# A change to a kernel

A Trainium2 kernel in raw Bass. Each change is traced through the code before it is run; then its result is given, and at the end why.

## The inputs

From the reference program:

~~~python
D_MODEL = 1024
BATCH = 1
SEQ = 512
DEPTH = 1
RWKV_HEAD = 64
RWKV_WIDTH = D_MODEL
RWKV_HEADS = RWKV_WIDTH // RWKV_HEAD
DECAY_LORA = 64
ICLR_LORA = 64
VALUE_LORA = 32
GATE_LORA = 128
RWKV_GN_EPS = 64e-5
MAMBA_EXPAND = 2
MAMBA_INNER = MAMBA_EXPAND * D_MODEL
MAMBA_HEAD = 64
MAMBA_HEADS = MAMBA_INNER // MAMBA_HEAD
MAMBA_GROUPS = 4
MAMBA_STATE = 128
MAMBA_CONV = 4
SSD_CHUNK = 128
MAMBA_XBC = MAMBA_INNER + 2 * MAMBA_GROUPS * MAMBA_STATE
RWKV_COLS = 3 * RWKV_WIDTH + DECAY_LORA + ICLR_LORA + GATE_LORA
MAMBA_COLS = MAMBA_INNER + MAMBA_XBC + MAMBA_HEADS
GATE_COLS = 2 * D_MODEL
IN_COLS = RWKV_COLS + MAMBA_COLS + GATE_COLS
N_EXPERT_GROUPS = 4
EXPERTS_PER_GROUP = 8
N_EXPERTS = N_EXPERT_GROUPS * EXPERTS_PER_GROUP
TOP_K_INNER = 2
EXPERT_FF = D_MODEL // 2
EXPERT_BLOCK = 256
NORM_EPS = 1e-6
kernel_name = 'hybrid_rwkv7_mamba2_hmoe_block'
~~~

The reference program's inputs, by name, type and shape:

~~~text
x: float32 [1, 512, 1024]
norm1_g: float32 [1, 1024]
w_in: float32 [1, 1024, 10528]
mu_rwkv: float32 [1, 3328]
w0: float32 [1, 1024]
w_decay2: float32 [1, 64, 1024]
a0: float32 [1, 1024]
w_iclr2: float32 [1, 64, 1024]
w_gate2: float32 [1, 128, 1024]
k_k: float32 [1, 1024]
k_a: float32 [1, 1024]
r_k: float32 [1, 16, 64]
lnx_g: float32 [1, 1024]
lnx_b: float32 [1, 1024]
w_rwkv_o: float32 [1, 1024, 1024]
w_v1: float32 [0, 1024, 32]
mu_v: float32 [0, 32]
v0: float32 [0, 1024]
w_v2: float32 [0, 32, 1024]
conv_w: float32 [1, 4, 3072]
conv_b: float32 [1, 3072]
dt_bias: float32 [1, 32]
a_log: float32 [1, 32]
d_skip: float32 [1, 32]
mnorm_g: float32 [1, 2048]
w_mamba_o: float32 [1, 2048, 1024]
w_out: float32 [1, 1024, 1024]
norm2_g: float32 [1, 1024]
w_rg: float32 [1, 1024, 4]
b_rg: float32 [1, 4]
w_re: float32 [1, 1024, 32]
b_re: float32 [1, 32]
w_e1: float32 [1, 32, 1024, 512]
w_e3: float32 [1, 32, 1024, 512]
w_e2: float32 [1, 32, 512, 1024]
final_g: float32 [1024]
~~~

## The kernel

This version passes the check below. Parts that the changes do not touch are left out, as marked.

~~~python
import concourse.bass as bass
from concourse import mybir
from contextlib import ExitStack
F32 = mybir.dt.float32
I32 = mybir.dt.int32
ALU = mybir.AluOpType
ACT = mybir.ActivationFunctionType
AX = mybir.AxisListType
P = 128
D_MODEL = 1024
SEQ = 512
TILES = SEQ // P
KT = D_MODEL // P
RWKV_HEAD = 64
PAIRS = D_MODEL // P
# ... lines 16 to 18 left out
GROUPS = 4
HEADS_PER_GROUP = 8
MAMBA_HEADS = GROUPS * HEADS_PER_GROUP
# ... lines 22 to 26 left out
C_COL = B_COL + GROUPS * P
DT_COL = C_COL + GROUPS * P
GATE_COL = DT_COL + MAMBA_HEADS
N_GROUPS = 4
N_EXPERTS = 32
# ... lines 32 to 38 stand in the diff
LEVELS = 6
def hybrid_block_kernel(nc, a, out):
    ctx = ExitStack()
    with ctx:
        def sem(name):
            return ctx.enter_context(nc.semaphore(name))
        def sb(name, cols):
            return ctx.enter_context(nc.sbuf_tensor(name, [P, cols], F32))
        hT_t = sb("hT", KT * SEQ)
        ygT_t = sb("ygT", PAIRS * SEQ)
        ymT_t = sb("ymT", 16 * SEQ)
# ... lines 50 to 52 left out
        hT = hT_t[:, :].rearrange("p (k t) -> p k t", k=KT)
        ygT = ygT_t[:, :].rearrange("p (k t) -> p k t", k=PAIRS)
        ymT = ymT_t[:, :].rearrange("p (k t) -> p k t", k=16)
# ... lines 56 to 64 left out
        ident, head_ones, ones = kc(P), kc(P), kc(P)
# ... lines 66 to 76 left out
        oprm = kc(8)
        dt_tok = kc(TILES * MAMBA_HEADS)
        acs_tok = kc(TILES * MAMBA_HEADS)
        s_small = kc(64)
# ... lines 81 to 85 left out
        bk = [b[:, :] for b in bank]
        acs_d = nc.dram_tensor("acs_d", [MAMBA_HEADS, SEQ], F32, kind="Internal").ap()
        xs_d = nc.dram_tensor("xs_d", [XS_ROWS, D_MODEL], F32, kind="Internal").ap()
# ... lines 89 to 100 left out
        idx_i = ctx.enter_context(nc.sbuf_tensor("idx_i", [P, 2 * (P + 1)], I32))
# ... lines 102 to 134 left out
        xbcT = kb2(6 * SEQ).rearrange("p (m t) -> p m t", m=6)
        b_tk = kb2(SEQ)
        xdt = kb2(TILES * 512).rearrange("p (j n) -> p j n", j=TILES)
        xe = [kb2(512) for _ in range(2)]
        m_sb = [kb2(1024).rearrange("p (h t) -> p h t", h=8) for _ in range(2)]
        c_sb = [kb2(1024).rearrange("p (h t) -> p h t", h=8) for _ in range(2)]
        acs_bc = kb2(8 * SEQ).rearrange("p (h t) -> p h t", h=8)
        e_bc = kb2(8 * SEQ).rearrange("p (h t) -> p h t", h=8)
        state = [kb2(512) for _ in range(2)]
        s_dec = kb2(512)
# ... lines 145 to 149 left out
        SLOT = 12288
        w1_sb = [arena[:, s_ * SLOT:s_ * SLOT + 4096].rearrange("p (k n) -> p k n", k=KT) for s_ in range(2)]
        w3_sb = [arena[:, s_ * SLOT + 4096:s_ * SLOT + 8192].rearrange("p (k n) -> p k n", k=KT) for s_ in range(2)]
        w2_sb = [arena[:, s_ * SLOT + 8192:s_ * SLOT + 12288].rearrange("p (k n) -> p k n", k=FT) for s_ in range(2)]
# ... lines 154 to 159 stand in the diff
        t_b = [mg(SEQ), mg(SEQ)]
        x1_tok = ygT_t[:, :].rearrange("p (t d) -> p t d", t=TILES)
# ... lines 162 to 169 left out
        k8 = taker(ring_t)
        lg = k8(TILES * 36).rearrange("p (t n) -> p t n", t=TILES)
        g_l = lg[:, :, 0:4]
        e_l = lg[:, :, 4:36]
        rt = [k8(TILES * 32).rearrange("p (t n) -> p t n", t=TILES) for _ in range(7)]
        gs = [k8(TILES * 4).rearrange("p (t n) -> p t n", t=TILES) for _ in range(3)]
        sm = [k8(TILES) for _ in range(12)]
# ... lines 177 to 188 stand in the diff
        xs_sb = [k7(D_MODEL)[0:BLOCK] for _ in range(2)]
        xgT = k7(KT * BLOCK).rearrange("p (k s) -> p k s", k=KT)
        silu_hi = k7(EXPERT_FF)[BLOCK:2 * BLOCK]
        hid = k7(EXPERT_FF)[0:BLOCK]
        hidT = k7(FT * BLOCK).rearrange("p (k s) -> p k s", k=FT)
# ... lines 194 to 213 left out
        (pool_step, z_ready, taps_act, taps_done, xbc_ready, acs_bc_in, e_bc_ready, bt_tr) = (
            sem(n) for n in "pool_step z_ready taps_act taps_done xbc_ready acs_bc_in e_bc_ready bt_tr".split())
        (bt_tok_ready, xt_tr, xdt_ready, cprm_ready, d_ready, m_exp, m_ready, cb_mm) = (
            sem(n) for n in "bt_tok_ready xt_tr xdt_ready cprm_ready d_ready m_exp m_ready cb_mm".split())
        (c_ready, ym_mm, st_mm, te_in, te_ready, xe_ready, st_ready, yskip_ready) = (
            sem(n) for n in "c_ready ym_mm st_mm te_in te_ready xe_ready st_ready yskip_ready".split())
        (yg_ready, ysq_ready, gn_mm, gn_ready, act_group, dve_group, sig_ready, merged_ready) = (
# ... lines 221 to 228 stand in the diff
            sem(n) for n in "silu_ready hid_ready hid_tr hidT_ready y2_mm ycopy_a ycopy_b yst0".split())
        (yst1, yg_in0, yg_in1, experts_done, ysum, final_ready, out_stored) = (
            sem(n) for n in "yst1 yg_in0 yg_in1 experts_done ysum final_ready out_stored".split())
        w_loaded = [sem(f"w_loaded{i}") for i in range(5)]
        slot_done = [sem(f"slot_done{i}") for i in range(5)]
        def chain(eng, step, base):
            count = [0]
            def link(ins):
                ins.then_inc(step, 1)
                count[0] += 1
                eng.wait_ge(step, base + count[0])
# ... lines 240 to 244 left out
        BASE_PAIR = [1, 1, 0, 0, 0]
        BASE_GROUP = [BASE_PAIR[i] + (PAIRS if i < 3 else 0) for i in range(5)]
# ... lines 247 to 258 left out
        E_W1, E_W3, E_W2 = a["w_e1"][0], a["w_e3"][0], a["w_e2"][0]
        block = ctx.enter_context(nc.Block())
        @block.sync
        def _(sp):
            for t in range(TILES):
                sp.dma_start(x_tok[:, t, :], a["x"][0, t * P:(t + 1) * P, :]).then_inc(x_in, 16)
            def row(dst, src, n):
                sp.dma_start(dst[0:n, :], src.rearrange("(n m) -> n m", m=P)).then_inc(rows_in, 16)
# ... lines 267 to 296 left out
            sp.wait_ge(act_pair, PAIRS)
            sp.wait_ge(pe_pair, PAIRS)
# ... lines 299 to 330 stand in the diff
                sp.dma_start(x1_tok[:, t, :], a["x"][0, t * P:(t + 1) * P, :]).then_inc(x_in, 16)
            sp.dma_start(g2_bc, a["norm2_g"].broadcast_to([P, D_MODEL])).then_inc(router_in, 16)
            sp.dma_start(gf_bc, a["final_g"].unsqueeze(0).broadcast_to([P, D_MODEL])).then_inc(router_in, 16)
            sp.dma_start(wr_sb[:, :, 0:4], a["w_rg"][0].rearrange("(k p) m -> p k m", p=P)).then_inc(router_in, 16)
# ... lines 335 to 357 stand in the diff
            sp.wait_ge(out_stored, 16 * TILES)
        @block.gpsimd
        def _(pool):
# ... lines 361 to 402 left out
            def group(g):
                for j in range(TILES):
                    if j > 0:
                        if j == 1:
                            pool.wait_ge(e_bc_ready, g + 1)
                            pool.wait_ge(xbc_ready, g * 6 + 6)
                        if j == 3:
                            pool.wait_ge(ym_mm, g * 4 + 2)
                        nc.gpsimd.tensor_tensor(
                            c_sb[j % 2], e_bc[:, :, j * P:(j + 1) * P],
                            xbcT[:, 5, j * P:(j + 1) * P].unsqueeze(1).broadcast_to([P, 8, P]), ALU.mult
                        ).then_inc(c_ready, 1)
                for j in range(TILES):
                    if j == 0:
                        pool.wait_ge(z_ready, g * 4 + 4)
                    pool.wait_ge(yskip_ready, g * 4 + j + 1)
                    nc.gpsimd.tensor_tensor(y_g[:, :, j * P:(j + 1) * P],
                                            y_m4[j % 2], zs[:, :, j * P:(j + 1) * P], ALU.mult
                                            ).then_inc(yg_ready, 1)
# ... lines 422 to 432 stand in the diff
                    nc.gpsimd.indirect_dma_start(
# ... lines 434 to 454 stand in the diff
                for k in range(2):
                    if t > 0:
                        pool.wait_ge(ysum, 2 * (t - 1) + k + 1)
                    nc.gpsimd.indirect_dma_start(
                        out=y_rows[k], out_offset=None, in_=xs_d,
# ... lines 460 to 464 left out
        def _(act):
# ... lines 466 to 543 left out
            with act.Fori(0, PAIRS) as c:
                pair(c)
                act.wait_ge(dve_pair, c + 1)
                act.wait_ge(bm_ready, c * 7 + 7)
# ... lines 548 to 555 stand in the diff
                                         bias=cprm[:, 5 * t + 4:5 * t + 5]).then_inc(taps_act, 1)
                    if t > 0:
                        act.wait_ge(taps_done, g * 6 + t)
# ... lines 559 to 564 stand in the diff
                        nc.scalar.activation(b_tk, bk[6], ACT.Copy).then_inc(bt_tok_ready, 1)
                    wait_group(act, 6 + m, g)
                    nc.scalar.activation(zs[:, m, :], bk[(6 + m) % 4], ACT.Silu).then_inc(z_ready, 1)
                for j in range(TILES):
                    act.wait_ge(te_in, g * 4 + j + 1)
                    nc.scalar.activation(te[j % 2], te[j % 2], ACT.Exp).then_inc(te_ready, 1)
                    act.wait_ge(d_ready, g * 4 + j + 1)
                    nc.scalar.activation(m_sb[j % 2], m_sb[j % 2], ACT.Exp).then_inc(m_exp, 1)
                act.wait_ge(yg_ready, g * 4 + 4)
                act.wait_ge(dve_done_e, g + 1)
                nc.scalar.activation(ysq2, y_g.rearrange("p m t -> p (m t)"), ACT.Square).then_inc(ysq_ready, 1)
                act.wait_ge(gn_ready, g + 1)
# ... lines 577 to 585 stand in the diff
                        act.wait_ge(merged_ready, jj * 2 + u - 1)
# ... lines 587 to 599 left out
            for t in range(TILES):
                for h in range(2):
                    act.wait_ge(norm_tr, 2 * TILES + 2 * t + h + 1)
                    nc.scalar.activation(h2T[:, 4 * h:4 * h + 4, t * P:(t + 1) * P],
                                         bk[h].rearrange("p (k t) -> p k t", k=4), ACT.Copy).then_inc(h2T_ready, 1)
            act.wait_ge(r_exp_in, 1)
# ... lines 606 to 631 stand in the diff
                act.wait_ge(ms_ready, t + 3)
                nc.scalar.activation(sm[1][:, t:t + 1], sm[1][:, t:t + 1], ACT.Sqrt).then_inc(rms_ready, 1)
        @block.vector
        def _(dve):
# ... lines 636 to 718 left out
            def pair(c):
# ... lines 720 to 766 left out
                for j in range(TILES):
# ... lines 768 to 777 left out
                    for h in range(2):
# ... lines 779 to 781 left out
                        if j == 0:
                            ins = V.tensor_scalar(dst, bk[5][q, q], f, None, ALU.mult)
                        else:
                            ins = V.scalar_tensor_tensor(dst, bk[5][q, q], f, fs[q, q], ALU.mult, ALU.add)
# ... lines 786 to 810 left out
            def group(g):
# ... lines 812 to 814 left out
                for t in range(6):
# ... lines 816 to 818 left out
                    for k in range(1, TAPS):
                        x = xbcT[:, t, k:SEQ]
                        ins = V.scalar_tensor_tensor(x, bk[t % 4][:, 0:SEQ - k], cprm[:, 5 * t + 3 - k:5 * t + 4 - k], x,
# ... lines 822 to 824 left out
                        else:
                            ins.then_inc(taps_done, 1)
                for j in range(TILES):
                    dve.wait_ge(xt_tr, g * 4 + j + 1)
                    V.tensor_tensor(xdt[:, j, :].rearrange("p (h n) -> p h n", h=8), bk[4 + j % 2].rearrange("p (h n) -> p h n", h=8),
# ... lines 830 to 836 stand in the diff
                        dve.wait_ge(ym_mm, g * 4 + j - 1)
                    V.tensor_tensor(te[j % 2], acs_bc[:, :, j * P + P - 1], at, ALU.subtract).then_inc(te_in, 1)
                    link(V.tensor_tensor(m_sb[j % 2], acs_bc[:, :, tj], at.unsqueeze(2).broadcast_to([P, 8, P]), ALU.subtract))
                    V.tensor_tensor(m_sb[j % 2], m_sb[j % 2], neg_tri.unsqueeze(1).broadcast_to([P, 8, P]), ALU.add
                                    ).then_inc(d_ready, 1)
                    if j < TILES - 1:
                        dve.wait_ge(te_ready, g * 4 + j + 1)
                        dve.wait_ge(xdt_ready, g * 4 + j + 1)
                        if j == 2:
                            dve.wait_ge(st_mm, g * 3 + 1)
                        V.tensor_tensor(xe[j % 2].rearrange("p (h n) -> p h n", h=8), xdt[:, j, :].rearrange("p (h n) -> p h n", h=8),
                                        te[j % 2].unsqueeze(2).broadcast_to([P, 8, RWKV_HEAD]), ALU.mult).then_inc(xe_ready, 1)
                    dve.wait_ge(m_exp, g * 4 + j + 1)
# ... lines 850 to 867 stand in the diff
                    if j >= 2:
# ... lines 869 to 877 stand in the diff
                dve.wait_ge(act_group, g + 1)
                link(V.reciprocal(rstd2, rstd2))
                for m in range(4):
                    ins = V.scalar_tensor_tensor(ymT_t[:, bass.ds(g * 4 * SEQ + m * SEQ, SEQ)], y_g[:, m, :], oprm[:, m:m + 1], rstd2,
                                                 ALU.mult, ALU.mult)
                ins.then_inc(dve_group, 1)
                assert link.count[0] == GROUP_STEPS
# ... lines 885 to 893 stand in the diff
                    n = jj * 2 + u
# ... lines 895 to 915 left out
            lk(V.tensor_copy(pri, idx_i[:, 0:32]))
# ... lines 917 to 924 stand in the diff
            for t in range(TILES):
                lk(V.tensor_tensor(lg[:, t, :], bk[4][:, t * 36:(t + 1) * 36], br_bc, ALU.add))
            lk(V.tensor_reduce(sm[2], g_l, AX.X, ALU.max))
            lk(V.tensor_tensor(gs[0], g_l, bc(sm[2], 4), ALU.is_equal))
            V.tensor_tensor(gs[1], g_l, bc(sm[2], 4), ALU.subtract).then_inc(r_exp_in, 1)
# ... lines 930 to 936 left out
            for k in range(2):
# ... lines 938 to 943 left out
                if k == 0:
                    lk(V.tensor_scalar(rt[3], oh, -3.0 * BIG, None, ALU.mult))
                    lk(V.tensor_tensor(rt[0], rt[0], rt[3], ALU.add))
            V.tensor_tensor(rt[3], rt[1], rt[2], ALU.add).then_inc(sel_ready, 1)
            V.tensor_tensor(sm[5], sm[7], sm[6], ALU.subtract).then_inc(r_exp_in, 1)
# ... lines 949 to 970 stand in the diff
            lk(V.tensor_scalar(sm[9], sm[5], 1.0, None, ALU.add))
# ... lines 972 to 980 stand in the diff
                    w = i * 2 + u
                    dve.wait_ge(silu_ready, w + 1)
                    V.tensor_tensor(hid, silu_hi, bk[2 * u + 1][BLOCK:P, :], ALU.mult).then_inc(hid_ready, 1)
                    if not first:
                        dve.wait_ge(YST[u], i * 16)
# ... lines 986 to 996 stand in the diff
                for k in range(2):
# ... lines 998 to 1007 left out
        def _(pe):
            T = nc.tensor
            def mm(dst, lhsT, rhs, start, stop):
                return T.matmul(dst, lhsT, rhs, start=start, stop=stop, skip_group_check=True)
            def project(dst, slot, src, uses, m=P):
                pe.wait_ge(w_loaded[slot], uses)
                for k in range(KT):
                    last = mm(dst, ring[slot][:, k, 0:m], src[:, k, :], k == 0, k == KT - 1)
                last.then_inc(slot_done[slot], 1)
# ... lines 1017 to 1042 left out
            def pair(c, more):
# ... lines 1044 to 1110 left out
                for j in range(TILES):
                    tj = slice(j * P, (j + 1) * P)
# ... lines 1113 to 1145 left out
            for i in range(3):
                project(bk[i], i, hT, (1 + BASE_PAIR[i]) * 16)
            with pe.Fori(0, PAIRS - 1) as c:
                pair(c, True)
                pe.wait_ge(dve_pair, c + 1)
# ... lines 1151 to 1163 stand in the diff
                    last = T.transpose(bk[6][:, tj], xbcT[:, 4, tj], ident)
                last.then_inc(bt_tr, 1)
                for j in range(TILES):
                    tj = slice(j * P, (j + 1) * P)
                    if j >= 2:
                        pe.wait_ge(xdt_ready, g * 4 + j - 1)
                    for m in range(4):
# ... lines 1171 to 1190 stand in the diff
                        pe.wait_ge(st_ready, g * 3 + j)
                    if j >= 2:
                        pe.wait_ge(yskip_ready, g * 4 + j - 1)
                    for h in range(8):
                        half, m = h % 2, h // 2
                        dst = bk[4 + j % 2][half * 64:half * 64 + 64, m * P:(m + 1) * P]
                        hs = slice(h * RWKV_HEAD, (h + 1) * RWKV_HEAD)
                        last = mm(dst, xdt[:, j, hs], m_sb[j % 2][:, h, :], m == 0, j == 0)
# ... lines 1199 to 1204 stand in the diff
                last.then_inc(gn_mm, 1)
# ... lines 1206 to 1216 stand in the diff
                        pe.wait_ge(merged_ready, jj * 2 + u - 1)
                    for s in range(5):
# ... lines 1219 to 1224 stand in the diff
            merge_products(0, True)
            with pe.Fori(1, KT // 2) as jj:
                merge_products(jj, False)
            pe.wait_ge(merged_ready, KT)
# ... lines 1229 to 1251 left out
            for t in range(TILES):
                o = bk[5][:, t * 32:(t + 1) * 32]
                mm(o, tri2[:, 0:P], rt[3][:, t, :], True, t == 0)
                for t2 in range(t):
                    mm(o, ones, rt[3][:, t2, :], False, t2 == t - 1)
# ... lines 1257 to 1286 stand in the diff
                    for k in range(FT):
# ... lines 1288 to 1296 stand in the diff
def kernel(**inputs):
    import numpy as np
# ... lines 1299 to 1309 left out
~~~

## The check

Each version is built for the chip and then run in the instruction-level simulator with its race detector on. The run must end, and the outputs must be finite and agree with the reference within bounds. A version can fail by a data race, a semaphore race, a deadlock, NaN or inf, wrong values, a read of memory that it has not written, or a refusal by the build. The simulator fills memory that was never written with NaN and refuses most reads of bytes that still belong to an earlier tile.

## Change 1, to the kernel above

~~~diff
--- before.py
+++ after.py
@@ -32,7 +32,8 @@
 EXPERT_FF = 512
 FT = EXPERT_FF // P
 BLOCK = 64
-MAX_BLOCKS = 2 * SEQ // BLOCK + N_EXPERTS
+MAX_EXTRA = 2 * SEQ // BLOCK
+MAX_BLOCKS = N_EXPERTS + MAX_EXTRA
 XS_ROWS = (MAX_BLOCKS + 2) * BLOCK
 KAPPA = 0.6065306597126334
 BIG = 1.0e30
@@ -154,6 +155,7 @@
         merged = arena[:, SLOT + 8192:SLOT + 12288].rearrange("p (k t) -> p k t", k=KT)
         w_out_sb = arena[:, SLOT:SLOT + 8192].rearrange("p (k n) -> p k n", k=KT)
         mg = taker(arena)
+        mg(8192)
         sg_a = [mg(SEQ), mg(SEQ)]
         sg_b = [mg(SEQ), mg(SEQ)]
         t_a = [mg(SEQ), mg(SEQ)]
@@ -177,12 +179,12 @@
         thr = k8(32 * 8).rearrange("p (n b) -> p n b", n=32)
         over = k8(32 * 8).rearrange("p (n b) -> p n b", n=32)
         pri = k8(32)
-        nblk, incl, row0 = k8(32), k8(32), k8(32)
+        extra, incl, away, home = k8(32), k8(32), k8(32), k8(32)
         ones32 = k8(32)
         r_f = [k8(TILES), k8(TILES)]
-        item_w = k8(MAX_BLOCKS)
+        item_w = k8(MAX_EXTRA)
         item_f = k8(MAX_BLOCKS + 2)
-        item_c = k8(MAX_BLOCKS * 32).rearrange("p (w n) -> p w n", w=MAX_BLOCKS)
+        item_c = k8(MAX_EXTRA * 32).rearrange("p (w n) -> p w n", w=MAX_EXTRA)
         r_i = ctx.enter_context(nc.sbuf_tensor("r_i", [P, 2 * TILES], I32))
         item_i = ctx.enter_context(nc.sbuf_tensor("item_i", [P, MAX_BLOCKS + 2], I32))
         k7 = taker(ymT_t)
@@ -221,8 +223,8 @@
             sem(n) for n in "yg_ready ysq_ready gn_mm gn_ready act_group dve_group sig_ready merged_ready".split())
         (w_out_in, router_in, out_mm, x1_done, h2_ready, h2T_ready, logit_mm, r_exp_in) = (
             sem(n) for n in "w_out_in router_in out_mm x1_done h2_ready h2T_ready logit_mm r_exp_in".split())
-        (r_exp, sel_ready, pos_mm, scattered, items_out, w1_in0, w1_in1, w3_in0) = (
-            sem(n) for n in "r_exp sel_ready pos_mm scattered items_out w1_in0 w1_in1 w3_in0".split())
+        (r_exp, sel_ready, pos_mm, scattered, rows_out, items_out, w1_in0, w1_in1, w3_in0) = (
+            sem(n) for n in "r_exp sel_ready pos_mm scattered rows_out items_out w1_in0 w1_in1 w3_in0".split())
         (w3_in1, w2_in0, w2_in1, xb_in0, xb_in1, xg_tr, xg_ready, h13_mm) = (
             sem(n) for n in "w3_in1 w2_in0 w2_in1 xb_in0 xb_in1 xg_tr xg_ready h13_mm".split())
         (silu_ready, hid_ready, hid_tr, hidT_ready, y2_mm, ycopy_a, ycopy_b, yst0) = (
@@ -299,32 +301,42 @@
             sp.wait_ge(bm_ready, PAIRS * 7)
             sp.wait_ge(acs_stored, 16)
             def load_group(g, first):
-                sp.dma_start(acs_bc, acs_d[bass.ds(g * HEADS_PER_GROUP, HEADS_PER_GROUP), :].unsqueeze(0)
-                             .broadcast_to([P, HEADS_PER_GROUP, SEQ])).then_inc(acs_bc_in, 16)
                 for t in range(10):
                     s = t % 5
                     if not first or t >= 5 or s < 3:
                         sp.wait_ge(slot_done[s], g * 2 + BASE_GROUP[s] + t // 5)
                     col, step = GROUP_COLS[t]
                     sp.dma_start(ring[s], w_cols(w_in, 0, g * step + col)).then_inc(w_loaded[s], 16)
+                    if t == 3:
+                        if not first:
+                            sp.wait_ge(m_exp, g * TILES)
+                        sp.dma_start(acs_bc, acs_d[bass.ds(g * HEADS_PER_GROUP, HEADS_PER_GROUP), :].unsqueeze(0)
+                                     .broadcast_to([P, HEADS_PER_GROUP, SEQ])).then_inc(acs_bc_in, 16)
             load_group(0, True)
             with sp.Fori(1, GROUPS) as g:
-                sp.wait_ge(yg_ready, g * TILES)
-                sp.wait_ge(dve_group, g)
-                sp.wait_ge(act_group, g)
                 load_group(g, False)
-            with sp.Fori(0, KT) as j:
+            def load_merge(j):
                 for s, (name, kt0, col) in enumerate(MERGE_MATS):
                     sp.wait_ge(slot_done[s], j + BASE_MERGE[s])
                     sp.dma_start(ring[s], w_cols(a[name][0], kt0, j * P + col)).then_inc(w_loaded[s], 16)
+            load_merge(0)
             sp.wait_ge(dve_group, GROUPS)
             sp.wait_ge(act_group, GROUPS)
             sp.wait_ge(yg_ready, GROUPS * TILES)
             sp.wait_ge(gn_mm, GROUPS)
+            with sp.Fori(1, KT) as j:
+                load_merge(j)
             for h in range(2):
                 sp.dma_start(w_out_sb[:, :, h * 512:(h + 1) * 512],
                              a["w_out"][0][:, h * 512:(h + 1) * 512].rearrange("(k p) m -> p k m", p=P)
                              ).then_inc(w_out_in, 16)
+            W1_IN, W3_IN, W2_IN = [w1_in0, w1_in1], [w3_in0, w3_in1], [w2_in0, w2_in1]
+            def load_w13(e, u):
+                sp.dma_start(w1_sb[u], E_W1[bass.ds(e, 1)].rearrange("o (p k) n -> p (o k) n", k=KT)).then_inc(W1_IN[u], 16)
+                sp.dma_start(w3_sb[u], E_W3[bass.ds(e, 1)].rearrange("o (p k) n -> p (o k) n", k=KT)).then_inc(W3_IN[u], 16)
+            def load_w2(e, u):
+                sp.dma_start(w2_sb[u], E_W2[bass.ds(e, 1)].rearrange("o (p k) n -> p (o k) n", k=FT)).then_inc(W2_IN[u], 16)
+            load_w13(0, 0)
             for s in range(5):
                 wait_merge(sp, s, KT - 1)
             for t in range(TILES):
@@ -335,23 +347,21 @@
             sp.dma_start(wr_sb[:, :, 4:36], a["w_re"][0].rearrange("(k p) m -> p k m", p=P)).then_inc(router_in, 16)
             sp.dma_start(br_bc[:, 0:4], a["b_rg"].broadcast_to([P, 4])).then_inc(router_in, 16)
             sp.dma_start(br_bc[:, 4:36], a["b_re"].broadcast_to([P, 32])).then_inc(router_in, 16)
-            sp.wait_ge(items_out, 2)
-            n_pairs = sp.value_load(item_i[0:1, MAX_BLOCKS:MAX_BLOCKS + 1], min_val=8, max_val=MAX_BLOCKS // 2)
-            W1_IN, W3_IN, W2_IN = [w1_in0, w1_in1], [w3_in0, w3_in1], [w2_in0, w2_in1]
-            def load_expert(w, u, first):
-                e = sp.value_load(item_i[0:1, bass.ds(w, 1)], min_val=0, max_val=N_EXPERTS - 1)
-                if not first:
+            sp.wait_ge(merged_ready, KT)
+            load_w2(0, 0)
+            sp.wait_ge(out_mm, 8)
+            load_w13(1, 1)
+            load_w2(1, 1)
+            sp.wait_ge(items_out, 1)
+            last_pair = sp.value_load(item_i[0:1, MAX_BLOCKS:MAX_BLOCKS + 1], min_val=N_EXPERTS // 2 - 1, max_val=MAX_BLOCKS // 2 - 1)
+            with sp.Fori(1, last_pair + 1) as i:
+                for u in range(2):
+                    w = i * 2 + u
+                    e = sp.value_load(item_i[0:1, bass.ds(w, 1)], min_val=0, max_val=N_EXPERTS - 1)
                     sp.wait_ge(h13_mm, w - 1)
-                sp.dma_start(w1_sb[u], E_W1[bass.ds(e, 1)].rearrange("o (p k) n -> p (o k) n", k=KT)).then_inc(W1_IN[u], 16)
-                sp.dma_start(w3_sb[u], E_W3[bass.ds(e, 1)].rearrange("o (p k) n -> p (o k) n", k=KT)).then_inc(W3_IN[u], 16)
-                if not first:
+                    load_w13(e, u)
                     sp.wait_ge(y2_mm, w - 1)
-                sp.dma_start(w2_sb[u], E_W2[bass.ds(e, 1)].rearrange("o (p k) n -> p (o k) n", k=FT)).then_inc(W2_IN[u], 16)
-            for u in range(2):
-                load_expert(u, u, True)
-            with sp.Fori(1, n_pairs) as i:
-                for u in range(2):
-                    load_expert(i * 2 + u, u, False)
+                    load_w2(e, u)
             for t in range(TILES):
                 sp.wait_ge(final_ready, t + 1)
                 sp.dma_start(out[0, t * P:(t + 1) * P, :], x1_tok[:, t, :]).then_inc(out_stored, 16)
@@ -422,11 +432,8 @@
             y_m4 = [y_m.rearrange("p (m t) -> p m t", m=4), y_m_b.rearrange("p (m t) -> p m t", m=4)]
             with pool.Fori(0, GROUPS) as g:
                 group(g)
-                pool.wait_ge(dve_group, g + 1)
-                pool.wait_ge(act_group, g + 1)
-                pool.wait_ge(gn_mm, g + 1)
             pool.wait_ge(xs_zeroed, 16 * (XS_ROWS // P))
-            pool.wait_ge(items_out, 1)
+            pool.wait_ge(rows_out, 2)
             pool.wait_ge(h2_ready, TILES)
             for k in range(2):
                 for t in range(TILES):
@@ -434,21 +441,27 @@
                         out=xs_d, out_offset=bass.IndirectOffsetOnAxis(ap=r_i[:, k * TILES + t:k * TILES + t + 1], axis=0),
                         in_=h2_tok[:, t, :], in_offset=None).then_inc(scattered, 16)
             pool.wait_ge(scattered, 16 * 2 * TILES)
-            pool.wait_ge(items_out, 2)
+            pool.wait_ge(items_out, 1)
             pool.wait_ge(h2T_ready, 2 * TILES)
             pool.wait_ge(logit_mm, TILES)
-            n_pairs = pool.value_load(item_i[0:1, MAX_BLOCKS:MAX_BLOCKS + 1], min_val=8, max_val=MAX_BLOCKS // 2)
+            last_pair = pool.value_load(item_i[0:1, MAX_BLOCKS:MAX_BLOCKS + 1], min_val=N_EXPERTS // 2 - 1, max_val=MAX_BLOCKS // 2 - 1)
             XB_IN, YST = [xb_in0, xb_in1], [yst0, yst1]
             pool.dma_start(xs_sb[0], xs_d[0:BLOCK, :]).then_inc(XB_IN[0], 16)
             pool.dma_start(xs_sb[1], xs_d[BLOCK:2 * BLOCK, :]).then_inc(XB_IN[1], 16)
-            with pool.Fori(0, n_pairs) as i:
+            pool.wait_ge(xg_tr, 1)
+            pool.dma_start(xs_sb[0], xs_d[2 * BLOCK:3 * BLOCK, :]).then_inc(XB_IN[0], 16)
+            def expert_pair(i, final):
                 for u in range(2):
                     w = i * 2 + u
-                    pool.wait_ge(xg_tr, w + 1)
-                    pool.dma_start(xs_sb[u], xs_d[bass.ds((w + 2) * BLOCK, BLOCK), :]).then_inc(XB_IN[u], 16)
+                    if not (final and u == 1):
+                        pool.wait_ge(xg_tr, w + 2)
+                        pool.dma_start(xs_sb[1 - u], xs_d[bass.ds((w + 3) * BLOCK, BLOCK), :]).then_inc(XB_IN[1 - u], 16)
                     pool.wait_ge(ycopy_a, w + 1)
                     pool.wait_ge(ycopy_b, w + 1)
                     pool.dma_start(xs_d[bass.ds(w * BLOCK, BLOCK), :], y_out[u]).then_inc(YST[u], 16)
+            with pool.Fori(0, last_pair) as i:
+                expert_pair(i, False)
+            expert_pair(last_pair, True)
             pool.wait_ge(experts_done, 1)
             YG = [yg_in0, yg_in1]
             for t in range(TILES):
@@ -548,8 +561,6 @@
                 act.wait_ge(pe_pair, c + 1)
             def group(g):
                 act.wait_ge(cprm_ready, g + 1)
-                act.wait_ge(acs_bc_in, g * 16 + 16)
-                nc.scalar.activation(e_bc, acs_bc, ACT.Exp).then_inc(e_bc_ready, 1)
                 for t in range(6):
                     wait_group(act, t, g)
                     nc.scalar.activation(xbcT[:, t, :], bk[t % 4], ACT.Identity, scale=cprm[:, 5 * t + 3:5 * t + 4],
@@ -559,6 +570,8 @@
                         nc.scalar.activation(xbcT[:, t - 1, :], xbcT[:, t - 1, :], ACT.Silu).then_inc(xbc_ready, 1)
                 act.wait_ge(taps_done, g * 6 + 6)
                 nc.scalar.activation(xbcT[:, 5, :], xbcT[:, 5, :], ACT.Silu).then_inc(xbc_ready, 1)
+                act.wait_ge(acs_bc_in, g * 16 + 16)
+                nc.scalar.activation(e_bc, acs_bc, ACT.Exp).then_inc(e_bc_ready, 1)
                 for m in range(4):
                     if m == 2:
                         act.wait_ge(bt_tr, g + 1)
@@ -577,9 +590,7 @@
                 nc.scalar.activation(rstd2, rstd2, ACT.Sqrt).then_inc(act_group, 1)
             with act.Fori(0, GROUPS) as g:
                 group(g)
-                act.wait_ge(dve_group, g + 1)
-                act.wait_ge(yg_ready, g * TILES + TILES)
-                act.wait_ge(gn_mm, g + 1)
+            act.wait_ge(dve_group, GROUPS)
             def gates(jj, first):
                 for u in range(2):
                     if not first:
@@ -606,26 +617,31 @@
             nc.scalar.activation(gs[1], gs[1], ACT.Exp).then_inc(r_exp, 1)
             act.wait_ge(r_exp_in, 2)
             nc.scalar.activation(sm[5], sm[5], ACT.Exp).then_inc(r_exp, 1)
-            act.wait_ge(items_out, 2)
+            act.wait_ge(items_out, 1)
             act.wait_ge(scattered, 16 * 2 * TILES)
-            n_pairs = act.value_load(item_i[0:1, MAX_BLOCKS:MAX_BLOCKS + 1], min_val=8, max_val=MAX_BLOCKS // 2)
+            last_pair = act.value_load(item_i[0:1, MAX_BLOCKS:MAX_BLOCKS + 1], min_val=N_EXPERTS // 2 - 1, max_val=MAX_BLOCKS // 2 - 1)
             YST = [yst0, yst1]
-            def expert_pair(i, first):
+            def copy_rows(w):
+                act.wait_ge(xg_tr, w + 1)
+                nc.scalar.activation(xgT, bk[6].rearrange("p (k s) -> p k s", k=KT), ACT.Copy).then_inc(xg_ready, 1)
+            def expert_pair(i, first, final):
                 for u in range(2):
                     w = i * 2 + u
-                    act.wait_ge(xg_tr, w + 1)
-                    nc.scalar.activation(xgT, bk[6].rearrange("p (k s) -> p k s", k=KT), ACT.Copy).then_inc(xg_ready, 1)
                     act.wait_ge(h13_mm, w + 1)
                     nc.scalar.activation(silu_hi, bk[2 * u][0:BLOCK, :], ACT.Silu).then_inc(silu_ready, 1)
+                    if not (final and u == 1):
+                        copy_rows(w + 1)
                     act.wait_ge(hid_tr, w + 1)
                     nc.scalar.activation(hidT, bk[7][:, 0:FT * BLOCK].rearrange("p (k s) -> p k s", k=FT), ACT.Copy).then_inc(hidT_ready, 1)
                     if not first:
                         act.wait_ge(YST[u], i * 16)
                     act.wait_ge(y2_mm, w + 1)
                     nc.scalar.activation(y_out[u][:, 0:512], bk[4][0:BLOCK, :], ACT.Copy).then_inc(ycopy_a, 1)
-            expert_pair(0, True)
-            with act.Fori(1, n_pairs) as i:
-                expert_pair(i, False)
+            copy_rows(0)
+            expert_pair(0, True, False)
+            with act.Fori(1, last_pair) as i:
+                expert_pair(i, False, False)
+            expert_pair(last_pair, False, True)
             for t in range(TILES):
                 act.wait_ge(ysum, 2 * t + 2)
                 done(act, nc.scalar.activation(sq_row, x1_tok[:, t, :], ACT.Square, accum_out=sm[0][:, t:t + 1]), sumsq_ready, 2 * TILES + t + 1)
@@ -830,7 +846,7 @@
                                     dt_tok[:, bass.ds(g * 8 + j * MAMBA_HEADS, 8)].unsqueeze(2).broadcast_to([P, 8, RWKV_HEAD]),
                                     ALU.mult).then_inc(xdt_ready, 1)
                 dve.wait_ge(acs_bc_in, g * 16 + 16)
-                for j in range(TILES):
+                def decays(j):
                     tj = slice(j * P, (j + 1) * P)
                     at = acs_tok[:, bass.ds(g * 8 + j * MAMBA_HEADS, 8)]
                     if j >= 2:
@@ -850,18 +866,21 @@
                     dve.wait_ge(cb_mm, g * 4 + j + 1)
                     V.tensor_tensor(m_sb[j % 2], m_sb[j % 2], bk[6][:, 0:P].unsqueeze(1).broadcast_to([P, 8, P]), ALU.mult
                                     ).then_inc(m_ready, 1)
-                    if j < TILES - 1:
-                        dve.wait_ge(st_mm, g * 3 + j + 1)
-                        if j == 0:
-                            V.tensor_copy(state[1], bk[7]).then_inc(st_ready, 1)
-                        else:
-                            if j == 1:
-                                dve.wait_ge(e_bc_ready, g + 1)
-                            dve.wait_ge(st_ready, g * 3 + j)
-                            link(V.tensor_tensor(s_dec.rearrange("p (h n) -> p h n", h=8),
-                                                      state[j % 2].rearrange("p (h n) -> p h n", h=8),
-                                                      e_bc[:, :, j * P + P - 1].unsqueeze(2).broadcast_to([P, 8, RWKV_HEAD]), ALU.mult))
-                            V.tensor_tensor(state[(j + 1) % 2], s_dec, bk[7], ALU.add).then_inc(st_ready, 1)
+                def next_state(j):
+                    dve.wait_ge(st_mm, g * 3 + j + 1)
+                    if j == 0:
+                        V.tensor_copy(state[1], bk[7]).then_inc(st_ready, 1)
+                        return
+                    if j == 1:
+                        dve.wait_ge(e_bc_ready, g + 1)
+                    dve.wait_ge(st_ready, g * 3 + j)
+                    link(V.tensor_tensor(s_dec.rearrange("p (h n) -> p h n", h=8),
+                                         state[j % 2].rearrange("p (h n) -> p h n", h=8),
+                                         e_bc[:, :, j * P + P - 1].unsqueeze(2).broadcast_to([P, 8, RWKV_HEAD]), ALU.mult))
+                    if j == 2:
+                        dve.wait_ge(ym_mm, g * 4 + 2)
+                    V.tensor_tensor(state[(j + 1) % 2], s_dec, bk[7], ALU.add).then_inc(st_ready, 1)
+                def skip(j):
                     dve.wait_ge(ym_mm, g * 4 + j + 1)
                     if j == 0:
                         dve.wait_ge(xbc_ready, g * 6 + 4)
@@ -869,9 +888,17 @@
                         dve.wait_ge(yg_ready, g * 4 + j - 1)
                     ym = [y_m, y_m_b][j % 2]
                     for m in range(4):
-                        ins = V.scalar_tensor_tensor(ym[:, m * P:(m + 1) * P], xbcT[:, m, tj], oprm[:, 4 + m:5 + m],
+                        ins = V.scalar_tensor_tensor(ym[:, m * P:(m + 1) * P], xbcT[:, m, j * P:(j + 1) * P], oprm[:, 4 + m:5 + m],
                                                      bk[4 + j % 2][:, m * P:(m + 1) * P], ALU.mult, ALU.add)
                     ins.then_inc(yskip_ready, 1)
+                decays(0)
+                next_state(0)
+                for j in range(TILES - 1):
+                    decays(j + 1)
+                    if j < TILES - 2:
+                        next_state(j + 1)
+                    skip(j)
+                skip(TILES - 1)
                 V.memset(s_small[:, 59:60], 0.0).then_inc(dve_done_e, 1)
                 dve.wait_ge(gn_mm, g + 1)
                 V.tensor_scalar(rstd2, bk[6], 1.0 / 512, 1e-5, ALU.mult, ALU.add).then_inc(gn_ready, 1)
@@ -885,9 +912,6 @@
             with dve.Fori(0, GROUPS) as g:
                 group(g)
                 dve.wait_ge(dve_group, g + 1)
-                dve.wait_ge(act_group, g + 1)
-                dve.wait_ge(yg_ready, g * TILES + TILES)
-                dve.wait_ge(gn_mm, g + 1)
             with dve.Fori(0, KT // 2) as jj:
                 link = chain(dve, dve_step, jj * MERGE_STEPS + steps + PAIRS * PAIR_STEPS + GROUPS * GROUP_STEPS)
                 for u in range(2):
@@ -917,8 +941,10 @@
             lk(V.tensor_scalar(pri, pri, -1.0, 32.0, ALU.mult, ALU.add))
             lk(V.memset(ones32, 1.0))
             for b in range(8):
-                lk(V.memset(thr[:, :, b], float(b * BLOCK)))
-            lk(V.tensor_copy(item_w, idx_i[:, 0:MAX_BLOCKS]))
+                lk(V.memset(thr[:, :, b], float((b + 1) * BLOCK)))
+            lk(V.tensor_copy(item_w, idx_i[:, 0:MAX_EXTRA]))
+            lk(V.tensor_copy(item_f[0:1, 0:N_EXPERTS], idx_i[0:1, 0:N_EXPERTS]))
+            lk(V.tensor_scalar(home, idx_i[:, 0:32], float(BLOCK), None, ALU.mult))
             bc = lambda x, n: x.unsqueeze(2).broadcast_to([P, TILES, n])
             row = lambda x, n: x.unsqueeze(1).broadcast_to([P, TILES, n])
             dve.wait_ge(logit_mm, TILES)
@@ -949,22 +975,28 @@
             dve.wait_ge(pos_mm, 1)
             lk(V.tensor_copy(rt[4].rearrange("p t n -> p (t n)"), bk[5][:, 0:P]))
             lk(V.tensor_tensor(over, bk[6][:, 0:32].unsqueeze(2).broadcast_to([P, 32, 8]), thr, ALU.is_gt))
-            lk(V.tensor_reduce(nblk, over, AX.X, ALU.add))
-            lk(V.tensor_tensor_scan(incl, ones32, nblk, 0.0, ALU.mult, ALU.add))
-            lk(V.tensor_tensor(row0, incl, nblk, ALU.subtract))
-            lk(V.tensor_scalar(row0, row0, float(BLOCK), None, ALU.mult))
-            lk(V.tensor_tensor(rt[4], rt[4], row(row0, 32), ALU.add))
+            lk(V.tensor_reduce(extra, over, AX.X, ALU.add))
+            lk(V.tensor_tensor_scan(incl, ones32, extra, 0.0, ALU.mult, ALU.add))
+            lk(V.tensor_tensor(away, incl, extra, ALU.subtract))
+            lk(V.tensor_scalar(away, away, float(BLOCK), float((N_EXPERTS - 1) * BLOCK), ALU.mult, ALU.add))
+            lk(V.tensor_tensor(away, away, home, ALU.subtract))
+            lk(V.tensor_scalar(rt[6], rt[4], float(BLOCK), None, ALU.is_ge))
+            lk(V.tensor_tensor(rt[6], rt[6], row(away, 32), ALU.mult))
+            lk(V.tensor_tensor(rt[4], rt[4], row(home, 32), ALU.add))
+            lk(V.tensor_tensor(rt[4], rt[4], rt[6], ALU.add))
             for k in range(2):
                 lk(V.tensor_tensor(rt[5], rt[4], rt[1 + k], ALU.mult))
                 lk(V.tensor_reduce(r_f[k], rt[5], AX.X, ALU.add))
-                lk(V.tensor_copy(r_i[:, k * TILES:(k + 1) * TILES], r_f[k]))
-            V.memset(s_small[:, 58:59], 0.0).then_inc(items_out, 1)
-            lk(V.tensor_tensor(item_c[0:1], incl[0:1].unsqueeze(1).broadcast_to([1, MAX_BLOCKS, 32]),
-                               item_w[0:1].unsqueeze(2).broadcast_to([1, MAX_BLOCKS, 32]), ALU.is_le))
-            lk(V.tensor_reduce(item_f[0:1, 0:MAX_BLOCKS], item_c[0:1], AX.X, ALU.add))
-            lk(V.tensor_scalar(item_f[0:1, 0:MAX_BLOCKS], item_f[0:1, 0:MAX_BLOCKS], float(N_EXPERTS - 1), None, ALU.min))
+                ins = V.tensor_copy(r_i[:, k * TILES:(k + 1) * TILES], r_f[k])
+                ins.then_inc(rows_out, 1)
+            lk(V.tensor_tensor(item_c[0:1], incl[0:1].unsqueeze(1).broadcast_to([1, MAX_EXTRA, 32]),
+                               item_w[0:1].unsqueeze(2).broadcast_to([1, MAX_EXTRA, 32]), ALU.is_le))
+            lk(V.tensor_reduce(item_f[0:1, N_EXPERTS:MAX_BLOCKS], item_c[0:1], AX.X, ALU.add))
+            lk(V.tensor_scalar(item_f[0:1, N_EXPERTS:MAX_BLOCKS], item_f[0:1, N_EXPERTS:MAX_BLOCKS],
+                               float(N_EXPERTS - 1), None, ALU.min))
             lk(V.tensor_scalar(item_w[0:1], item_w[0:1], incl[0:1, 31:32], None, ALU.is_lt))
-            lk(V.tensor_reduce(item_f[0:1, MAX_BLOCKS:MAX_BLOCKS + 1], item_w[0:1, 0::2], AX.X, ALU.add))
+            lk(V.tensor_reduce(s_small[0:1, 56:57], item_w[0:1, 0::2], AX.X, ALU.add))
+            lk(V.tensor_scalar(item_f[0:1, MAX_BLOCKS:MAX_BLOCKS + 1], s_small[0:1, 56:57], float(N_EXPERTS // 2 - 1), None, ALU.add))
             V.tensor_copy(item_i[0:1, 0:MAX_BLOCKS + 1], item_f[0:1, 0:MAX_BLOCKS + 1]).then_inc(items_out, 1)
             dve.wait_ge(r_exp, 2)
             lk(V.tensor_reduce(sm[4], gs[1], AX.X, ALU.add))
@@ -972,9 +1004,9 @@
             lk(V.tensor_tensor(sm[9], sm[9], sm[4], ALU.mult))
             lk(V.reciprocal(sm[10], sm[9]))
             lk(V.tensor_tensor(sm[11], sm[10], sm[5], ALU.mult))
-            dve.wait_ge(items_out, 2)
+            dve.wait_ge(items_out, 1)
             dve.wait_ge(scattered, 16 * 2 * TILES)
-            n_pairs = dve.value_load(item_i[0:1, MAX_BLOCKS:MAX_BLOCKS + 1], min_val=8, max_val=MAX_BLOCKS // 2)
+            last_pair = dve.value_load(item_i[0:1, MAX_BLOCKS:MAX_BLOCKS + 1], min_val=N_EXPERTS // 2 - 1, max_val=MAX_BLOCKS // 2 - 1)
             YST = [yst0, yst1]
             def expert_pair(i, first):
                 for u in range(2):
@@ -986,11 +1018,11 @@
                     dve.wait_ge(y2_mm, w + 1)
                     V.tensor_copy(y_out[u][:, 512:1024], bk[5][BLOCK:P, :]).then_inc(ycopy_b, 1)
             expert_pair(0, True)
-            with dve.Fori(1, n_pairs) as i:
+            with dve.Fori(1, last_pair + 1) as i:
                 expert_pair(i, False)
             for u in range(2):
-                dve.wait_ge(YST[u], n_pairs * 16)
-                dve.wait_ge([xb_in0, xb_in1][u], n_pairs * 16 + 16)
+                dve.wait_ge(YST[u], last_pair * 16 + 16)
+                dve.wait_ge([xb_in0, xb_in1][u], last_pair * 16 + 32)
             V.memset(s_small[:, 57:58], 0.0).then_inc(experts_done, 1)
             YG = [yg_in0, yg_in1]
             for t in range(TILES):
@@ -1151,13 +1183,12 @@
                 pe.wait_ge(act_pair, c + 1)
                 pe.wait_ge(bm_ready, c * 7 + 7)
             pair(PAIRS - 1, False)
-            def group(g):
-                def tile(t):
-                    if t >= 4:
-                        pe.wait_ge(taps_done, g * 6 + t - 3)
-                    project(bk[t % 4], t % 5, hT, (g * 2 + BASE_GROUP[t % 5] + t // 5 + 1) * 16)
-                for t in range(8):
-                    tile(t)
+            def group_tile(g, t):
+                project(bk[t % 4], t % 5, hT, (g * 2 + BASE_GROUP[t % 5] + t // 5 + 1) * 16)
+            def group(g, more):
+                for t in range(4, 8):
+                    pe.wait_ge(taps_done, g * 6 + t - 3)
+                    group_tile(g, t)
                 pe.wait_ge(xbc_ready, g * 6 + 5)
                 for j in range(TILES):
                     tj = slice(j * P, (j + 1) * P)
@@ -1171,20 +1202,19 @@
                         last = T.transpose(bk[4 + j % 2][:, m * P:(m + 1) * P], xbcT[:, m, tj], ident)
                     last.then_inc(xt_tr, 1)
                 for t in (8, 9):
-                    tile(t)
-                pe.wait_ge(bt_tok_ready, g + 1)
-                pe.wait_ge(xbc_ready, g * 6 + 6)
-                pe.wait_ge(xdt_ready, g * 4 + 4)
-                for j in range(TILES):
-                    tj = slice(j * P, (j + 1) * P)
+                    pe.wait_ge(taps_done, g * 6 + t - 3)
+                    group_tile(g, t)
+                def scores(j):
                     if j > 0:
                         pe.wait_ge(m_ready, g * 4 + j)
+                    tj = slice(j * P, (j + 1) * P)
                     mm(bk[6][:, 0:P], xbcT[:, 4, tj], xbcT[:, 5, tj], True, True).then_inc(cb_mm, 1)
-                    if j < TILES - 1:
-                        pe.wait_ge(xe_ready, g * 3 + j + 1)
-                        if j > 0:
-                            pe.wait_ge(st_ready, g * 3 + j)
-                        mm(bk[7], b_tk[:, tj], xe[j % 2], True, True).then_inc(st_mm, 1)
+                def state_part(j):
+                    pe.wait_ge(xe_ready, g * 3 + j + 1)
+                    if j > 0:
+                        pe.wait_ge(st_ready, g * 3 + j)
+                    mm(bk[7], b_tk[:, j * P:(j + 1) * P], xe[j % 2], True, True).then_inc(st_mm, 1)
+                def outputs(j):
                     pe.wait_ge(m_ready, g * 4 + j + 1)
                     if j > 0:
                         pe.wait_ge(c_ready, g * 3 + j)
@@ -1199,6 +1229,24 @@
                         if j > 0:
                             last = mm(dst, state[j % 2][:, hs], c_sb[j % 2][:, h, :], False, True)
                     last.then_inc(ym_mm, 1)
+                def next_tile(t):
+                    if more:
+                        pe.wait_ge(z_ready, g * 4 + [3, 4, 1, 2][t])
+                        group_tile(g + 1, t)
+                pe.wait_ge(bt_tok_ready, g + 1)
+                pe.wait_ge(xbc_ready, g * 6 + 6)
+                pe.wait_ge(xdt_ready, g * 4 + 4)
+                scores(0)
+                next_tile(0)
+                state_part(0)
+                for j in range(TILES - 1):
+                    scores(j + 1)
+                    outputs(j)
+                    if j < TILES - 2:
+                        next_tile(j + 1)
+                        state_part(j + 1)
+                outputs(TILES - 1)
+                next_tile(3)
                 pe.wait_ge(ysq_ready, g + 1)
                 for m in range(4):
                     last = mm(bk[6], ones, ysq2[:, m * SEQ:(m + 1) * SEQ], m == 0, m == 3)
@@ -1206,11 +1254,11 @@
             pe.wait_ge(dve_pair, PAIRS)
             pe.wait_ge(act_pair, PAIRS)
             pe.wait_ge(bm_ready, PAIRS * 7)
-            with pe.Fori(0, GROUPS) as g:
-                group(g)
-                pe.wait_ge(dve_group, g + 1)
-                pe.wait_ge(act_group, g + 1)
-                pe.wait_ge(yg_ready, g * TILES + TILES)
+            for t in range(4):
+                group_tile(0, t)
+            with pe.Fori(0, GROUPS - 1) as g:
+                group(g, True)
+            group(GROUPS - 1, False)
             def merge_products(jj, first):
                 for u in range(2):
                     if not first:
@@ -1219,6 +1267,8 @@
                         uses = (jj * 2 + u + BASE_MERGE[s] + 1) * 16
                         src = [ygT, hT, hT, ymT[:, 0:KT], ymT[:, KT:2 * KT]][s]
                         pe.wait_ge(w_loaded[s], uses)
+                        if first and u == 0 and s == 3:
+                            pe.wait_ge(dve_group, GROUPS)
                         for k in range(KT):
                             last = mm(bk[4 * u + min(s, 3)], ring[s][:, k, :], src[:, k, :], k == 0 and s < 4, k == KT - 1 and s != 3)
                         last.then_inc(slot_done[s], 1)
@@ -1257,30 +1307,37 @@
             for t in range(TILES):
                 last = mm(bk[6][:, 0:32], ones, rt[3][:, t, :], t == 0, t == TILES - 1)
             last.then_inc(pos_mm, 1)
-            pe.wait_ge(items_out, 2)
-            n_pairs = pe.value_load(item_i[0:1, MAX_BLOCKS:MAX_BLOCKS + 1], min_val=8, max_val=MAX_BLOCKS // 2)
+            pe.wait_ge(items_out, 1)
+            last_pair = pe.value_load(item_i[0:1, MAX_BLOCKS:MAX_BLOCKS + 1], min_val=N_EXPERTS // 2 - 1, max_val=MAX_BLOCKS // 2 - 1)
             W1_IN, W3_IN, W2_IN, XB_IN = [w1_in0, w1_in1], [w3_in0, w3_in1], [w2_in0, w2_in1], [xb_in0, xb_in1]
-            def expert_pair(i, first):
+            def rows_in_block(w, u, seen):
+                pe.wait_ge(XB_IN[u], seen)
+                for k in range(KT):
+                    last = mm(bk[6][:, k * BLOCK:(k + 1) * BLOCK], xs_sb[u][:, k::KT], ident[0:BLOCK, 0:BLOCK], True, True)
+                last.then_inc(xg_tr, 1)
+            def first_products(w, u, seen):
+                pe.wait_ge(xg_ready, w + 1)
+                pe.wait_ge(W1_IN[u], seen)
+                pe.wait_ge(W3_IN[u], seen)
+                for k in range(KT):
+                    mm(bk[2 * u][0:BLOCK, :], xgT[:, k, :], w1_sb[u][:, k, :], k == 0, k == KT - 1)
+                    last = mm(bk[2 * u + 1][BLOCK:P, :], xgT[:, k, :], w3_sb[u][:, k, :], k == 0, k == KT - 1)
+                last.then_inc(h13_mm, 1)
+            def expert_pair(i, first, final):
                 for u in range(2):
                     w = i * 2 + u
-                    seen = (i + 1) * 16
-                    pe.wait_ge(XB_IN[u], seen)
-                    for k in range(KT):
-                        last = mm(bk[6][:, k * BLOCK:(k + 1) * BLOCK], xs_sb[u][:, k::KT], ident[0:BLOCK, 0:BLOCK], True, True)
-                    last.then_inc(xg_tr, 1)
-                    pe.wait_ge(xg_ready, w + 1)
-                    pe.wait_ge(W1_IN[u], seen)
-                    pe.wait_ge(W3_IN[u], seen)
-                    for k in range(KT):
-                        mm(bk[2 * u][0:BLOCK, :], xgT[:, k, :], w1_sb[u][:, k, :], k == 0, k == KT - 1)
-                        last = mm(bk[2 * u + 1][BLOCK:P, :], xgT[:, k, :], w3_sb[u][:, k, :], k == 0, k == KT - 1)
-                    last.then_inc(h13_mm, 1)
+                    more = not (final and u == 1)
+                    next_seen = (i + 1 + u) * 16
+                    if more:
+                        rows_in_block(w + 1, 1 - u, next_seen)
                     pe.wait_ge(hid_ready, w + 1)
                     for k in range(FT):
                         last = mm(bk[7][:, k * BLOCK:(k + 1) * BLOCK], hid[:, k::FT], ident[0:BLOCK, 0:BLOCK], True, True)
                     last.then_inc(hid_tr, 1)
+                    if more:
+                        first_products(w + 1, 1 - u, next_seen)
                     pe.wait_ge(hidT_ready, w + 1)
-                    pe.wait_ge(W2_IN[u], seen)
+                    pe.wait_ge(W2_IN[u], (i + 1) * 16)
                     if not first or u > 0:
                         pe.wait_ge(ycopy_a, w)
                         pe.wait_ge(ycopy_b, w)
@@ -1288,9 +1345,12 @@
                         mm(bk[4][0:BLOCK, :], hidT[:, k, :], w2_sb[u][:, k, 0:512], k == 0, k == FT - 1)
                         last = mm(bk[5][BLOCK:P, :], hidT[:, k, :], w2_sb[u][:, k, 512:1024], k == 0, k == FT - 1)
                     last.then_inc(y2_mm, 1)
-            expert_pair(0, True)
-            with pe.Fori(1, n_pairs) as i:
-                expert_pair(i, False)
+            rows_in_block(0, 0, 16)
+            first_products(0, 0, 16)
+            expert_pair(0, True, False)
+            with pe.Fori(1, last_pair) as i:
+                expert_pair(i, False, False)
+            expert_pair(last_pair, False, True)
 _INS = ['x', 'norm1_g', 'w_in', 'mu_rwkv', 'w0', 'w_decay2', 'a0', 'w_iclr2', 'w_gate2', 'k_k', 'k_a', 'r_k', 'lnx_g',
         'lnx_b', 'w_rwkv_o', 'conv_w', 'conv_b', 'dt_bias', 'a_log', 'd_skip', 'mnorm_g', 'w_mamba_o', 'w_out', 'norm2_g',
         'w_rg', 'b_rg', 'w_re', 'b_re', 'w_e1', 'w_e3', 'w_e2', 'final_g']
~~~

### Trace

1. Hunks in order.
- Constants: `MAX_EXTRA` = 16, `MAX_BLOCKS` = 48 (as before), `XS_ROWS` = 3200.
- `mg(8192)` shifts sg_a, sg_b, t_a and t_b inside `arena`.
- Router scratch: `extra`, `away` and `home` are new; `item_w` and `item_c` shrink.
- Semaphore `rows_out` is added and `items_out` now reaches 1.
- SP: `acs_bc` load moves to t == 3 behind `m_exp`; `load_merge(0)` moves early; the first expert weights are prefetched.
- Pool: group waits go, and xs loads run further ahead.
- ACT: `e_bc` moves later, group waits go, and `copy_rows` is pipelined.
- DVE: `decays`, `next_state` and `skip` are interleaved; routing becomes home block plus extras.
- PE: tiles 0..3 of the next group run inside the current one, merge products start early, expert stages are pipelined.

2. Arena. The eight mg buffers take 4096 columns, now 8192..12288. `w_out_sb` is 12288..20480 and `merged` 20480..24576, so they are disjoint. `w1_sb[0]` and `w3_sb[0]` are 0..8192, which the merge buffers now avoid. Lines 162 to 169 are left out and are not guessed at.

3. Could a next-group projection overwrite a live bank? Tiles 6, 7, 8, 9 use bk[2], bk[3], bk[0], bk[1], drained as `z_ready` 1, 2, 3, 4. `next_tile(t)` waits for [3,4,1,2][t], which matches bk[0..3]. DVE tap reads of bk[0], bk[1] ended before tiles 8 and 9 (`taps_done` +5, +6). In the next group, tile 4 waits for its `taps_done` 1.

4. Removed group waits. ACT in g+1 follows its Sqrt of g, which follows `gn_ready`, so `gn_mm`, all `skip` calls and `yg_ready` 4g+4 are past. Hence xbcT, zs, e_bc, b_tk and ysq2 are free. Pool writes c_sb only after `e_bc_ready` g+2 in trip g+1, and y_g only after that trip's `yskip_ready`, beyond `dve_group`. PE touches bk[4..6] in g+1 only after `xbc_ready` 6(g+1)+5. Each access named here is still covered by another wait.

5. `acs_bc` reload for g waits `m_exp` ≥ 4g. The te and m_sb subtractions precede `d_ready`, and the `e_bc` Exp is earlier on ACT's FIFO. Can this starve PE? `next_tile(0..2)` needs slots 0..2, and slot 3 is issued before the wait as well. `m_exp` 4 needs `decays(3)`, which needs `ym_mm` 2 from `outputs(1)` and follows `next_state(2)`, which needs `st_mm` 3 from `state_part(2)`, before which only `next_tile(0)` to `(2)` run. No cycle there.

6. Interleave on both engines.
- PE: scores0, state0, scores1, outputs0, state1, scores2, outputs1, state2, scores3, outputs2, outputs3.
- DVE: decays0, state0, decays1, state1, skip0, decays2, state2, skip1, decays3, skip2, skip3.

state1 on PE waits for xe 2 from decays1, whose `cb_mm` 2 comes from scores1. outputs2 needs `yskip_ready` 1 from skip0. `next_state(2)` needs `ym_mm` 2 and, of `st_ready`, outputs1 needs only 1. Each dependency points backwards.

7. Does `next_state(2)` overwrite state[1] while outputs1 reads it? `if j == 2: dve.wait_ge(ym_mm, g * 4 + 2)` closes that. state[0], written by `next_state(1)`, is not read by outputs0. s_dec is rewritten only after `st_ready` 2. Two linked products remain, so the step count is unchanged.

8. Merge. bk[0..2] are written first; z reads of the last group precede `ysq_ready`, which PE waited for. bk[3] and u = 1's bk[4..7] come after `dve_group` 4, as do the ymT reads. ACT writes sg after `dve_group` 4.

9. Prefetch. `load_w13(0, 0)` follows the four group-end waits. `load_w2(0, 0)` covers sg/t and waits `merged_ready` 8. Slot 1 covers w_out and merged and waits `out_mm` 8. The `out_mm` increments are left out; half-tile counts such as `2 * TILES + 2 * t + h + 1` are consistent with eight, but the count is unseen. Blocks 0 and 1 belong to experts 0 and 1 in the new table, so constants are right.

10. Routing numbers. For count c, extra = number of (b+1)*64 below c: c = 64 gives 0, 65 gives 1. The sum stays under 16. For pos ≥ 64, row = pos + home + 64*excl + 31*64 − home = 64*(32+excl) + pos − 64, correct. Items 32..47 count `incl <= w` and are clamped to 31. With total 3, even w below 3 are 0 and 2, so last_pair = 17 and blocks 0..35 cover 35 needed. Maximum 15+8 = 23 meets max_val. `item_f` 0..48 is fully written before its copy. idx_i is int32 in SBUF feeding VectorE, which converts integers exactly at this size. s_small column 56 is written before its read; other users of it are not printed.

11. `rows_out` gets one increment per r_i half on the copy itself, and Pool waits for 2. Both halves have landed before the scatter.

12. xs loads. Slot 0 starts with block 0, then block 2 after `xg_tr` 1. At w, block w+3 enters slot 1−u after `xg_tr` w+2. The final trip loads 2L+3 ≤ 49, rows ending at 3200 = XS_ROWS. Each slot receives L+2 loads, matching `last_pair * 16 + 32`. PE waits (i+1+u)*16, correct for odd blocks and the next even one. One load per semaphore is in flight, as the Trainium skill's page "DMA: Bandwidth & Descriptors" demands.

13. Expert buffers.
- bk[6] for w+1 is written after `xg_ready` w+1 was met.
- xgT for w+1 is written after `h13_mm` w+1.
- First products of w+1 come after `hid_ready` w+1, so the older gate banks are drained.
- silu_hi for w+1 needs `h13_mm` w+2, issued after `hid_ready` w+1. hid is free likewise, since the PSUM page of the Trainium skill states that matmuls complete in program order.
- hidT for w+1 needs `hid_tr` w+2, after y2 of w. bk[7] waits through `hidT_ready`.

Could ACT's `copy_rows(w + 1)` stall hidT? It needs `xg_tr` w+2, which PE issues before waiting for hid. SP needs `y2_mm` w−1 before w+1's weights, already met when PE wants them.

14. Ends: L ≥ 15, so first and final trips differ. DVE's Fori(1, L+1) covers L−1+1 trips, total L+1 pairs; YST reaches (L+1)*16, matching its wait. Stores of block w never meet loads of w+3.

15. Weighing: no fault is shown by printed lines. The riskiest new access is the early write of bk[0..3] for the next group, closed by `pe.wait_ge(z_ready, g * 4 + [3, 4, 1, 2][t])`. Residual risk lies in left-out lines: the `out_mm` count and the placement of buffers near `mg`. The forecast is a pass.

Verdict before the run: it passes the check (chance of passing: 83 in 100).

### Result

The version passed the check.

## Why change 1 passed

A near version failed with a data race:

~~~text
RaceCondition: Single-core race (core 0)
READ(ymT) without proper synchronization with prior op WRITE(ymT) which is DVE instruction #887, but this READ is only synchronized with DVE instructions through #884.
Prior Instruction I-1985 : DVE TensorScalarPtr out=[dt.float32@ymT_set:R[DVE_tmp_1983][[8192, 128], [1, 512]]] in=[dt.float32@arena_set+23552:[[26240, 128], [1, 512]], dt.float32@const_set+2496:[[3600, 128], [1, 1]], dt.float32@arena_set+25600:[[26240, 128], [1, 512]]] op0=AluOpType.mult reverse0=False op1=AluOpType.mult reverse1=False apply_transpose=False is_tensor_scalar_addr=False is_scalar_tensor_tensor=True is_tensor_tensor_scan=False negate_second_output=False 
[cut]
~~~

From that version to this one (the hunks that bear on the fault; 14 others are left out):

~~~diff
--- before.py
+++ after.py
@@ -1269,4 +1268,6 @@
                         src = [ygT, hT, hT, ymT[:, 0:KT], ymT[:, KT:2 * KT]][s]
                         pe.wait_ge(w_loaded[s], uses)
+                        if first and u == 0 and s == 3:
+                            pe.wait_ge(dve_group, GROUPS)
                         for k in range(KT):
                             last = mm(bk[4 * u + min(s, 3)], ring[s][:, k, :], src[:, k, :], k == 0 and s < 4, k == KT - 1 and s != 3)
~~~

The easiest place to break is the start of the merge. PE no longer waits for `dve_group` after each group. The merge loads stood before SP's end-of-group waits in the old code too, and `load_merge(0)` still does, so `w_loaded[3]` and the first `w_loaded[4]` of the merge say nothing about the last group's `ymT` writes; PE's own wait had ordered them. After `gn_mm`, DVE still has to run `gn_ready`, the reciprocal and four writes to `ymT_t`.

PE's `if first and u == 0 and s == 3: pe.wait_ge(dve_group, GROUPS)` holds back the first read of `ymT`, while `ygT` and `hT` products in bk[0..2] may run ahead. The increment sits on the last of the four writes, and later `ymT` reads follow on PE. The wait also keeps u = 1 off bk[6] until DVE has read it.

The near version lacked these two lines. Its message names DVE #887, a `TensorScalarPtr` that writes `ymT` in 512 columns, and a READ ordered only through #884. The reader is not named. Only the last group's writes are unordered there, since PE's `taps_done` waits in each group cover the groups before it, and the last group fills blocks 12 to 15 of `ymT`; so the reader is likely a `ymT[:, KT:2 * KT]` matmul (s = 4), which follows s = 3 on PE. #884 is likely the `dve_done_e` memset, which PE reaches through `ysq_ready`; then #887 is the write for m = 0. The deciding rule, from the message and the code: a reader on another engine needs a wait that covers the write, here through the increment on the last of the four writes.

On a chip. No chip run of this version is shown, and a pass in the simulator leaves that open.

The trace in hindsight. The forecast was right. Step 8 decided it: it places the ymT reads after `dve_group` 4, though it quotes no line for that. Step 1 is false where it says that `load_merge(0)` moves early: the old loop over `KT` already stood before SP's end-of-group waits, and the change moves loads 1 to 7 behind them. The other steps hold. Recounted: last_pair is 17 for three extra blocks and 23 for fifteen, and each xs slot receives last_pair + 2 loads. Step 15 named bk[0..3] as the riskiest access, while the near version broke on `ymT`. Step 9 rested on the unprinted `out_mm` increments and step 2 passed over unprinted buffers; the pass settles both for the simulator only.

To carry over. When per-group waits are removed from a consumer engine, check that the first consumer of each result still waits on the increment of its last writer, since a weight-load semaphore whose load is issued ahead of the end-of-group waits does not imply it.
